# A change to a kernel

A Trainium2 kernel in raw Bass. Each change is traced through the code before it is run; then its result is given, and at the end why.

## The inputs

From the reference program:

~~~python
D_MODEL = 2048
BATCH = 1
SEQ = 256
DEPTH = 2
N_MIXERS = 2
HGRN_EXPAND = 128
HGRN_HEADS = D_MODEL // HGRN_EXPAND
HGRN_F_DIM = HGRN_HEADS * HGRN_EXPAND
HGRN_I_DIM = D_MODEL
HGRN_HEAD_I = HGRN_I_DIM // HGRN_HEADS
CHUNK = 64
CONV_WIDTH = 3
D_FF = 5632
EPS = 1e-6
N_HGRN = (DEPTH + 1) // 2
N_SC = DEPTH // 2
kernel_name = "hgrn2_shortconv_interleaved_trunk"
_drawn_inputs = setup_inputs
def setup_inputs(seed: int = 0) -> dict:
    key = jax.random.key(seed)
    ks = jax.random.split(key, 16)
    f32 = jnp.float32
    def w(k, shape, fan_in):
        return jax.random.normal(k, shape, f32) * (fan_in ** -0.5)
    def gain(k, shape):
        return 1.0 + 0.02 * jax.random.normal(k, shape, f32)
    return {
        "x": jax.random.normal(ks[0], (BATCH, SEQ, D_MODEL), f32),
        "norm_mix": gain(ks[1], (DEPTH, D_MODEL)),
        "norm_ffn": gain(ks[2], (DEPTH, D_MODEL)),
        "hgrn_w_in": w(ks[3], (N_HGRN, D_MODEL, 2 * HGRN_F_DIM + 2 * HGRN_I_DIM), D_MODEL),
        "hgrn_lb_table": 0.1 * jax.random.normal(ks[4], (DEPTH + 1, HGRN_F_DIM), f32),
        "hgrn_out_norm": gain(ks[5], (N_HGRN, HGRN_I_DIM)),
        "hgrn_w_out": w(ks[6], (N_HGRN, HGRN_I_DIM, D_MODEL), HGRN_I_DIM),
        "sc_w_in": w(ks[7], (N_SC, D_MODEL, 3 * D_MODEL), D_MODEL),
        "sc_conv": w(ks[8], (N_SC, CONV_WIDTH, D_MODEL), CONV_WIDTH),
        "sc_w_out": w(ks[9], (N_SC, D_MODEL, D_MODEL), D_MODEL),
        "ffn_w_up": w(ks[10], (DEPTH, D_MODEL, 2 * D_FF), D_MODEL),
        "ffn_conv": w(ks[11], (DEPTH, CONV_WIDTH, 2 * D_FF), CONV_WIDTH),
        "ffn_w_down": w(ks[12], (DEPTH, D_FF, D_MODEL), D_FF),
        "final_norm": gain(ks[13], (D_MODEL,)),
    }
def setup_inputs(seed=0):
    import zlib
    import numpy as np
    out = dict(_drawn_inputs(seed))
    spreads = {}
    factors = {'hgrn_lb_table': 7.612, 'hgrn_out_norm': 3.49, 'final_norm': 7.726, 'norm_ffn': 5.137}
    for name, (base, spread) in spreads.items():
        noise = np.random.default_rng([zlib.crc32(name.encode()), seed]).standard_normal(out[name].shape)
        drawn = base * np.exp(spread * noise) if base else spread * noise
        out[name] = __import__('jax').numpy.asarray(drawn.astype(out[name].dtype))
    for name, factor in factors.items():
        out[name] = (out[name] * factor).astype(out[name].dtype)
    return out
~~~

## The kernel

This version passes the check below. Parts that the changes do not touch are left out, as marked.

~~~python
from contextlib import ExitStack
import concourse.bass as bass
from concourse import mybir
F32 = mybir.dt.float32
F32R = mybir.dt.float32r
U8 = mybir.dt.uint8
ALU = mybir.AluOpType
ACT = mybir.ActivationFunctionType
P = 128
D = 2048
T = 256
FF = 5632
TAPS = 3
EPS = 1e-6
DT = D // P
FT = FF // P
HEADS = 16
TG = 4
GC = TG * P
KC = 2
KW = 4
TW = 2
GW = TW * P
RING = 4
STAGES = 2
SETS = 2
# ... lines 27 to 35 left out
class Phase:
    def __init__(self, before, n, groups, k_tiles, scales=0, corrects=True, parts=2, wide_group=None):
        self.n, self.groups, self.cpg, self.parts = n, groups, k_tiles // KC, parts
        self.cpi, self.api = groups * self.cpg, groups * parts
        self.wide_group = wide_group
        wide_parts = 0 if wide_group is None else parts
        self.scales, self.corrections = scales, self.api - wide_parts if corrects else 0
        self.c0 = before.c0 + before.n * before.cpi if before else 0
        self.a0 = before.a0 + before.n * before.api if before else 0
        self.scaled0 = before.scaled0 + before.n * before.scales if before else 0
        self.corr0 = before.corr0 + before.n * before.corrections if before else 0
        assert self.cpi % RING == 0 and self.c0 % RING == 0 and self.api % SETS == 0
    def wide(self, g):
        return self.parts == 1 or g == self.wide_group
    def steps(self, first, g):
        if self.wide(g):
            order = [(0, k) for k in range(self.cpg)]
# ... lines 53 to 59 stand in the diff
            order = [(part, k) for part in range(2) for k in range(self.cpg // 2)]
        last = self.cpg // (1 if self.wide(g) else self.parts) - 1
        return [(part, k, k == 0, k == last) for part, k in order]
    def runs(self, first, g, end):
        single = self.parts == 1 or self is HGRN_IN and first and g == 0
        paired = 0 if single else self.cpg - RUN if self is HGRN_OUT and first and g == 0 else end
        return [range(k, k + RUN) for k in range(0, paired, RUN)] + [range(k, k + 1) for k in range(paired, end)]
V_GROUP = 2
# ... lines 68 to 84 stand in the diff
S_RS_HGRN = 0
WARM = 16
S_HGRN = S_RS_HGRN + 1
LEVEL, OUTPUT = range(2)
PLAN = [(3, LEVEL, 0), (5, LEVEL, 1), (6, LEVEL, 2), (8, LEVEL, 3), (10, LEVEL, 4),
        (12, LEVEL, 5), (13, LEVEL, 6), (14, LEVEL, -1), (15, LEVEL, 7), (17, OUTPUT, 0)]
# ... lines 91 to 97 stand in the diff
S_RS_OUT = S_HGRN + HGRN_STAGES * HGRN_IN.n
S_RS_UP0 = S_RS_OUT + 1
S_DOWN = S_RS_UP0 + 1
# ... lines 101 to 108 stand in the diff
    if end > 2:
        with e.Fori(1, end) as i:
            body(i, False)
    elif end == 2:
        body(1, False)
    if peel_last:
        body(phase.n - 1, False)
def trunk(nc, x, parameters, hgrn_w_in, hgrn_w_out, sc_w_in, sc_w_out, ffn_w_up, ffn_w_down, final_norm, identity,
          level_masks, out):
    with ExitStack() as ctx:
        def sb(name, shape, dt=F32):
            return ctx.enter_context(nc.sbuf_tensor(name, shape, dt))
        def sem(name):
            return ctx.enter_context(nc.semaphore(name))
        with nc.sbuf_tensor("act", [P, FT, 2, T], F32R) as act:
            pass
        act_low = sb("act_low", [P, DT, 2, T], F32R)
        scratch_at = ExitStack()
        def scratch(name, shape, dt=F32):
            return scratch_at.enter_context(nc.sbuf_tensor(name, shape, dt))
        fpre = scratch("fpre", [P, TG, T])
        suf = scratch("suf", [P, TG, T])
        qh = scratch("qh", [P, TG, T])
        kh = scratch("kh", [P, TG, T])
        ql = scratch("ql", [P, 2, TG, P])
        kl = scratch("kl", [P, 2, TG, P])
        vt = scratch("vt", [P, TG, 2, P])
        a_diag = scratch("a_diag", [P, TG, 2, P])
        a_off = scratch("a_off", [P, TG, P])
        x_mirror = scratch("x_mirror", [P, DT, 2, P], F32R)
# ... lines 139 to 144 stand in the diff
        h_tok = scratch("h_tok", [P, T // P, D])
        final_w = scratch("final_w", [P, D])
        scratch_at.close()
        xn = sb("xn", [P, DT, 2, T], F32R)
        raw = sb("raw", [P, RING, KW, GW])
        w_parts = sb("w_parts", [P, RING, KW, 2, GW], F32R)
        corr = sb("corr", [P, TW, T])
        pad = sb("pad", [P, TG, T + TAPS - 1])
        ta = sb("ta", [P, TG, T])
        tb = sb("tb", [P, TG, T])
        sq_acc = sb("sq_acc", [P, 2, T])
        std = sb("std", [P, T + 2])
        rs = sb("rs", [P, T + 2])
        sq_tok = sb("sq_tok", [P, DT // TG, T // P])
# ... lines 159 to 167 left out
        acc = ctx.enter_context(nc.psum_tensor("acc", [P, SETS, TW, 2 * T], F32))
        side = ctx.enter_context(nc.psum_tensor("side", [P, STAGES, TG * T], F32))
        w_loaded = [sem(f"w_loaded{n}") for n in range(RING)]
# ... lines 171 to 174 left out
        x_loaded = [sem(f"x_loaded{n}") for n in range(DT // TG)]
# ... lines 176 to 180 left out
        hi_used = sem("hi_used")
        lo_used = sem("lo_used")
        acc_free = sem("acc_free")
        corr_ready = sem("corr_ready")
        scaled_ready = sem("scaled_ready")
# ... lines 186 to 202 left out
        mirror_ready = sem("mirror_ready")
        act_ready = sem("act_ready")
        var_ready = sem("var_ready")
        std_ready = sem("std_ready")
        gate_sig = sem("gate_sig")
        conv_ready = sem("conv_ready")
        silu_ready = sem("silu_ready")
        qk_ready = sem("qk_ready")
        product_ready = sem("product_ready")
        product_hi_ready = sem("product_hi_ready")
# ... lines 213 to 218 stand in the diff
        sq_tok_ready = sem("sq_tok_ready")
        first_block_done = sem("first_block_done")
        y_ready = sem("y_ready")
        y_scale = sem("y_scale")
        y_tok_ready = sem("y_tok_ready")
        y_last_ready = sem("y_last_ready")
        y_scaled = sem("y_scaled")
        y_stored = sem("y_stored")
# ... lines 227 to 237 stand in the diff
        def at(i, per, first):
            return i * per + first
        def rows_of(wide, w, k, part, col):
            if wide:
                return w[k * KC * P:(k + 1) * KC * P, bass.ds(col, GC)].rearrange("(k p) n -> p k n", p=P)
            return w[k * KW * P:(k + 1) * KW * P, bass.ds(col + part * GW, GW)].rearrange("(k p) n -> p k n", p=P)
        def raw_slot(wide, c):
            if wide:
                return raw[:, c % RING].rearrange("p a n -> p (a n)").rearrange("p (k n) -> p k n", k=KC)
            return raw[:, c % RING]
        @block.sync
        def _(sp):
            def move_h(m, a, q):
                src = turned_to[m % 2][a * QUARTER:(a + 1) * QUARTER].rearrange("p (b q n) -> p b q n", q=4, n=P)
# ... lines 252 to 262 stand in the diff
                                load_late_parameters()
                            sp.wait_ge(lo_ready, at(i, phase.cpi, c + 1))
                            sp.sem_inc(loads_begun, 1)
                            if first and phase is DOWN1:
                                for m, begin in enumerate(MOVE_H_AT):
                                    step = g * phase.cpg + kk - begin
                                    if step == 0:
                                        sp.wait_ge(h_turned, m + 1)
                                    if 0 <= step < 8:
                                        for q in range(step % 2 * 2, step % 2 * 2 + 2):
                                            move_h(m, step // 2, q)
                            if first and c == 0:
                                load_first(rows_of(phase.wide(g), w, k, part, column(i, g)))
                                continue
                            sp.dma_start(raw_slot(phase.wide(g), c), rows_of(phase.wide(g), w, k, part, column(i, g))) \
                                .then_inc(w_loaded[c % RING], 16)
                loop(sp, phase, body)
            def load_x(g):
                sp.dma_start(h[:, g * TG:(g + 1) * TG, :], x[:, g * TG:(g + 1) * TG, :]).then_inc(x_loaded[g], 16)
            def load_late_parameters():
                sp.dma_start(par[:, SC_CONV:], parameters[:, SC_CONV:]).then_inc(conv_par_loaded, 16)
                sp.dma_start(masks[:], level_masks).then_inc(masks_loaded, 16)
                sp.dma_start(ident[:], identity).then_inc(ident_loaded, 16)
            def load_first(rows):
                sp.dma_start(raw[:, 0, 0:KW // 2], rows[:, 0:KW // 2]).then_inc(first_rows_loaded, 16)
                sp.dma_start(raw[:, 0, KW // 2:], rows[:, KW // 2:]).then_inc(w_loaded[0], 16)
# ... lines 289 to 300 stand in the diff
                sp.dma_start(y[:, b, 2 * GC:3 * GC], y_tok[:, b, 2 * GC:3 * GC]).then_inc(y_stored, 16)
                sp.wait_ge(y_last_ready, b + 1)
                sp.dma_start(y[:, b, 3 * GC:], y_tok[:, b, 3 * GC:]).then_inc(y_stored, 16)
            sp.wait_ge(y_stored, 16 * 4 * (T // P))
        @block.gpsimd
        def _(pool):
            for t in (ones, sq_acc, pad):
                nc.gpsimd.memset(t[:], 1.0 if t is ones else 0.0).then_inc(inits, 1)
            nc.gpsimd.memset(sum_ones[:].bitcast(F32), 1.0).then_inc(inits, 1)
            nc.gpsimd.memset(a_diag[:], 0.0).then_inc(inits, 1)
        @block.scalar
        def _(act_e):
            act_e.dma_start(par[:, 0:SC_CONV], parameters[:, 0:SC_CONV]).then_inc(par_loaded, 16)
            act_e.dma_start(h[:, TW:TG, :], x[:, TW:TG, :]).then_inc(x_loaded[0], 16)
            def split(i, phase, c):
                act_e.wait_ge(w_loaded[c % RING], at(i, 4 * phase.cpi, 16 * (c // RING + 1)))
                act_e.wait_ge(hi_used, at(i, phase.cpi, c + 1))
                nc.scalar.activation(w_parts[:, c % RING, :, 0, :], raw[:, c % RING], ACT.Copy).then_inc(hi_ready, 1)
            def correction(i, phase, g, part, c):
                act_e.wait_ge(lo_used, at(i, phase.cpi, c + 1 + RING))
                a = g * phase.parts + part
                act_e.wait_ge(acc_free, at(i, phase.api, phase.a0 + a + SETS))
                nc.scalar.activation(corr[:], acc[:, a % SETS, :, T:], ACT.Copy).then_inc(corr_ready, 1)
            def values(i, b, c):
                if b == 0:
                    act_e.wait_ge(first_values_done, at(i, 1, 1))
                else:
                    act_e.wait_ge(lo_used, at(i, HGRN_IN.cpi, c + 1 + RING))
                nc.scalar.activation(vt[:, :, b, :], acc[:, b, 0, :].rearrange("p (j d) -> p j d", j=TG), ACT.Copy,
                                     scale=rs[:, T + b:T + b + 1]).then_inc(acc_free, 1)
            def phase_of(phase, pieces, peel_last=False, ahead=None):
                def body(i, first):
                    for g in range(phase.groups):
                        for kk, (part, _, _, ends) in enumerate(phase.steps(first, g)):
                            if ahead:
                                ahead(i, g, kk)
                            c = phase.c0 + g * phase.cpg + kk
                            last = isinstance(i, int) and i * phase.cpi + c + RING >= CHUNKS
                            if ends and g == phase.wide_group:
                                values(i, 0, c)
                            if not last:
                                split(i, phase, c + RING)
                            if ends and g == phase.wide_group:
                                values(i, 1, c)
                            elif ends and phase.corrections:
                                correction(i, phase, g, part, c)
                            pieces(i, first, g, kk)
                loop(act_e, phase, body, peel_last)
            def input_high_parts(g):
                act_e.wait_ge(x_loaded[g], 16)
                for part in range(TG // TW):
                    high_parts(g * TG + part * TW, NORM_MIX, TW).then_inc(input_hi_ready, 1)
            def root(n, width=T):
                act_e.wait_ge(var_ready, n + 1)
# ... lines 355 to 360 left out
            def residual(i, r, part, tile, weight):
                act_e.wait_ge(h_ready, at(i, 4, r + part + 1))
# ... lines 363 to 365 left out
            def residual_phase(phase, r0, weight, rs_n=None, carry=None):
                def pieces(i, first, g, kk):
                    if carry and first:
                        carry(g, kk)
                    if rs_n is not None and first and (g, kk) == (0, RS_AT):
                        root(rs_n)
                    part, _, _, ends = phase.steps(first, g)[kk]
                    tile = i * (2 * TG) + g * TG
                    if rs_n is not None and kk == phase.cpg - 1:
                        for part in range(phase.parts):
                            residual(i, r0 + g * phase.parts, part, tile, weight)
                    elif rs_n is None and ends:
                        residual(i, r0 + g * phase.parts, part, tile, weight)
                phase_of(phase, pieces)
            def up_phase(phase, n, rs_n):
# ... lines 381 to 389 stand in the diff
            act_e.wait_ge(par_loaded, 16)
            act_e.wait_ge(first_x_loaded, 16)
            high_parts(0, NORM_MIX, TW).then_inc(input_hi_ready, 1)
            act_e.wait_ge(first_rows_loaded, 16)
            act_e.wait_ge(hi_used, 1)
            nc.scalar.activation(w_parts[:, 0, 0:KW // 2, 0, :], raw[:, 0, 0:KW // 2], ACT.Copy).then_inc(first_rows_ready, 1)
            act_e.wait_ge(x_loaded[0], 16)
            high_parts(TW, NORM_MIX, TW).then_inc(input_hi_ready, 1)
            act_e.wait_ge(w_loaded[0], 16)
            nc.scalar.activation(w_parts[:, 0, KW // 2:, 0, :], raw[:, 0, KW // 2:], ACT.Copy).then_inc(hi_ready, 1)
            for c in range(1, RING):
# ... lines 401 to 403 left out
                if c == BOUND_AT:
                    act_e.wait_ge(lb_max_ready, 1)
                    nc.scalar.activation(lb_exp[:], lb_exp[:], ACT.Exp).then_inc(lb_exp_ready, 1)
            def output_steps(i, g, kk):
                if (g, kk) == (0, 0):
                    act_e.wait_ge(scaled_ready, at(i, HGRN_IN.scales, 3))
                    nc.scalar.activation(tb[:], ta[:], ACT.Sigmoid).then_inc(gate_sig, 1)
                if (g, kk) == (0, 3):
                    s = S_HGRN + HGRN_STAGES - 1
                    act_e.wait_ge(act_ready, at(i, 1, 1))
                    nc.scalar.activation(qh[:], side[:, s % STAGES].rearrange("p (j t) -> p j t", j=TG), ACT.Square) \
                        .then_inc(sq_ready, 1)
            def hgrn(i, first, g, kk):
                if first and g == 0 and kk in X_LATE:
                    input_high_parts(X_LATE[kk])
                if first and g == 0 and kk in SQUARES_AT:
                    n = SQUARES_AT.index(kk)
                    if n >= 2:
                        act_e.wait_ge(sq_sum, n - 1)
# ... lines 423 to 426 left out
                if first and g == 1 and kk % 2 == 1:
                    tiles = slice(kk // 2 * TG, (kk // 2 + 1) * TG)
                    act_e.wait_ge(xn_ready, (kk // 2 + 1) * 2)
# ... lines 430 to 433 left out
            def gates_and_products(i, g, kk):
                if (g, kk) in ((1, 0), (2, 0)):
                    act_e.wait_ge(scaled_ready, at(i, HGRN_IN.scales, g))
                    nc.scalar.activation(tb[:], ta[:], ACT.Sigmoid).then_inc(gate_sig, 1)
                n = (g - V_GROUP) * HGRN_IN.cpg + kk
                if n == PAIR_SPLIT:
                    act_e.wait_ge(product_ready, at(i, 2, 1))
                    nc.scalar.activation(pair_parts[:, 0], kl[:, 0].rearrange("p j t -> p (j t)"), ACT.Copy) \
                        .then_inc(product_hi_ready, 1)
                if n == OWN_HIGH:
                    act_e.wait_ge(product_ready, at(i, 2, 2))
# ... lines 445 to 452 left out
            def down(i, first, g, kk):
# ... lines 454 to 458 left out
                act_e.wait_ge(lo_used, DOWN0.c0 + (n + 1) * DOWN0.cpg + RING)
                if n:
                    act_e.wait_ge(stage_done, S_DOWN + n)
                for b in range(T // P):
                    o = nc.scalar.activation(sums[:, b], acc[:, (DOWN0.a0 + n) % SETS, b, :], ACT.Copy)
                o.then_inc(acc_free, 1)
# ... lines 465 to 473 left out
            def final(i, first, g, kk):
                if first and (g, kk) == (0, 0):
                    act_e.wait_ge(lo_used, DOWN1.c0 + RING)
                    act_e.dma_start(final_w[:], final_norm.partition_broadcast(P)).then_inc(final_w_loaded, 16)
# ... lines 478 to 484 left out
            def squares(n, b):
                act_e.wait_ge(sum_ready, n * (T // P) + b + 1)
# ... lines 487 to 489 left out
            def finish(b):
                act_e.wait_ge(var_ready, 6 + b)
                nc.scalar.activation(std[:, b:b + 1], std[:, b:b + 1], ACT.Sqrt).then_inc(std_ready, 1)
                act_e.wait_ge(y_ready, 2 * (T // P))
                act_e.wait_ge(y_scale, b + 1)
                for n in range(2):
                    y = y_tok[:, b, n * GC:(n + 1) * GC]
                    nc.scalar.activation(y, y, ACT.Copy, scale=rs[:, b:b + 1]).then_inc(y_scaled, 1)
                for n in range(2):
                    act_e.wait_ge(y_scaled, 2 * b + n + 1)
                    act_e.dma_start(out[0].rearrange("(b p) n -> p b n", p=P)[:, b, n * GC:(n + 1) * GC],
                                    y_tok[:, b, n * GC:(n + 1) * GC]).then_inc(y_stored, 16)
            phase_of(DOWN1, final, peel_last=True)
        @block.vector
        def _(dve):
# ... lines 505 to 515 left out
            def phase_of(phase, pieces, peel_last=False, ahead=None, into=None):
                def body(i, first):
                    links[2] = 0
                    for g in range(phase.groups):
                        for kk, (part, _, _, ends) in enumerate(phase.steps(first, g)):
                            c = phase.c0 + g * phase.cpg + kk
                            last = isinstance(i, int) and i * phase.cpi + c + RING >= CHUNKS
                            if ahead:
                                ahead(i, first, g, kk)
                            early = first and phase is HGRN_IN and g == 0
                            if early and ends:
                                corrected(i, phase, g, part, into(g))
                            if not last:
                                split(i, phase, c + RING)
                            if ends and phase.corrections and not early and g != phase.wide_group:
                                corrected(i, phase, g, part, into(g))
                            pieces(i, first, g, kk)
                    if first:
                        links[1] = links[2]
                    assert links[1] == links[2]
                links[1] = 0
                loop(dve, phase, body, peel_last)
                links[0] += phase.n * links[1]
                links[1] = links[2] = 0
            def split(i, phase, c):
                dve.wait_ge(hi_ready, at(i, phase.cpi, c + 1))
                dve.wait_ge(lo_used, at(i, phase.cpi, c + 1))
                v.tensor_tensor(w_parts[:, c % RING, :, 1, :], raw[:, c % RING],
                                w_parts[:, c % RING, :, 0, :].bitcast(F32), ALU.subtract).then_inc(lo_ready, 1)
# ... lines 545 to 549 left out
            def rms(n, stage, width=T):
# ... lines 551 to 555 left out
                v.sem_inc(stage_free, 1)
                dve.wait_ge(std_ready, n + 1)
                then(v.reciprocal(rs[:, 0:width], std[:, 0:width]))
            def corrected(i, phase, g, part, dst):
# ... lines 560 to 562 left out
                v.tensor_tensor(dst[:, part * TW:(part + 1) * TW, :], acc[:, a % SETS, :, 0:T], corr[:], ALU.add) \
                    .then_inc(acc_free, 1)
            def await_corrected(i, phase, g):
                dve.wait_ge(acc_free, at(i, phase.api, phase.a0 + (g + 1) * phase.parts + SETS))
            def scaled(i, phase, g, n, dst):
                await_corrected(i, phase, g)
                v.tensor_tensor(dst, dst, rs[:, None, 0:T].to_broadcast([P, TG, T]), ALU.mult) \
                    .then_inc(scaled_ready, 1)
            def await_scaled(i, phase, n):
                dve.wait_ge(scaled_ready, at(i, phase.scales, phase.scaled0 + n + 1))
# ... lines 573 to 586 left out
            def split_act(i, tile, src):
                dst = act[:, bass.ds(tile, TG), :, :]
                link(v.tensor_copy(dst[:, :, 0, :], src), i)
                v.tensor_tensor(dst[:, :, 1, :], src, dst[:, :, 0, :].bitcast(F32), ALU.subtract).then_inc(act_ready, 1)
            late = [0, 0]
            carried = []
# ... lines 593 to 609 left out
            def residual_phase(phase, r0, sq0, weight, rs_n=None, rs_stage=None, ahead=None):
                carry = carried.pop() if carried else None
                def pieces(i, first, g, kk):
# ... lines 613 to 621 left out
                    if rs_n is not None and kk == phase.cpg - 1:
                        await_corrected(i, phase, g)
                        link(v.tensor_tensor(tb[:], tb[:], rs[:, None, 0:T].to_broadcast([P, TG, T]), ALU.mult), i)
                        for part in range(phase.parts):
                            dst = h[:, bass.ds(tile + part * TW, TW), :]
                            v.tensor_tensor(dst, dst, tb[:, part * TW:(part + 1) * TW, :], ALU.add).then_inc(h_ready, 1)
                        for part in range(phase.parts):
                            dve.wait_ge(h_ready, at(i, 4, r + part + 1))
                            normed(i, phase, r, sq, part, tile, weight)
                    elif rs_n is None and ends:
                        a = g * phase.parts + part
                        c = phase.c0 + g * phase.cpg + kk
                        dst = h[:, bass.ds(tile + part * TW, TW), :]
                        dve.wait_ge(lo_used, at(i, phase.cpi, c + 1 + RING))
                        link(v.tensor_tensor(dst, dst, acc[:, a % SETS, :, 0:T], ALU.add), i)
                        v.tensor_tensor(dst, dst, acc[:, a % SETS, :, T:], ALU.add).then_inc(h_ready, 1)
                        dve.wait_ge(h_ready, at(i, 4, r + part + 1))
# ... lines 639 to 687 stand in the diff
                then(v.tensor_tensor(lb_max[:], lb_max[:], table[:, 2], ALU.max))
                v.tensor_tensor(lb_exp[:], table, lb_max[:, None, :].to_broadcast([P, 3, HEADS]), ALU.subtract) \
                    .then_inc(lb_max_ready, 1)
            def lower_bound_rest():
                dve.wait_ge(lb_exp_ready, 1)
                then(v.tensor_tensor(lb_max[:], lb_exp[:, 0], lb_exp[:, 1], ALU.add))
                then(v.tensor_tensor(lb_max[:], lb_max[:], lb_exp[:, 2], ALU.add))
                then(v.reciprocal(lb_max[:], lb_max[:]))
                then(v.tensor_tensor(lb[:], lb_exp[:, 0], lb_max[:], ALU.mult))
                then(v.tensor_scalar(one_less_lb[:], lb[:], -1.0, 1.0, ALU.mult, ALU.add))
            v.sem_inc(lo_ready, RING)
            v.sem_inc(acc_free, SETS)
            v.sem_inc(stage_free, STAGES)
# ... lines 701 to 718 left out
            def level_operands(i, m):
# ... lines 720 to 724 left out
                if n == 1:
                    link(v.tensor_tensor(q_to, halves(qh[:], n)[:, :, 1], pre[:, :, 1], ALU.mult), i)
                    v.tensor_tensor(kl[:, buf].rearrange("p j (w n) -> p (j w) n", n=n), q_to, halves(kh[:], n)[:, :, 0],
                                    ALU.mult).then_inc(product_ready, 1)
# ... lines 729 to 732 left out
                if n == P:
                    v.tensor_tensor(kl[:, buf], kh[:, :, 0:P], suf[:, :, 0:P], ALU.mult).then_inc(qk_ready, 1)
# ... lines 735 to 772 left out
            def late_link(i, ins):
                late[1] += 1
                ins.then_inc(late_chain, 1)
                dve.wait_ge(late_chain, at(i, late_links, late[1]))
            def output_steps(i, g, kk):
                if g:
                    return
                if kk == 0:
                    late[1] = 0
                    dve.wait_ge(stage_done, at(i, HGRN_STAGES, S_HGRN + HGRN_STAGES - 1))
                    v.sem_inc(stage_seen, 1)
# ... lines 784 to 787 left out
                if kk == 2:
# ... lines 789 to 797 left out
                    dst = act[:, bass.ds(i * TG, TG), :, :]
                    v.tensor_tensor(dst[:, :, 1, :], tb[:], dst[:, :, 0, :].bitcast(F32), ALU.subtract) \
                        .then_inc(act_ready, 1)
            def output_sums(i, g, kk):
# ... lines 802 to 804 left out
                v.sem_inc(stage_free, 1)
# ... lines 806 to 812 left out
            def hgrn(i, first, g, kk):
# ... lines 814 to 816 left out
                if first and g == 0 and kk in SQUARES_AT:
# ... lines 818 to 822 left out
                    if n_sq == DT // TG - 1:
                        v.sem_inc(sq_sum, 1)
# ... lines 825 to 827 left out
                    else:
                        v.sem_inc(sq_sum, 1)
# ... lines 830 to 846 left out
                if n == OWN_PRODUCT:
                    v.tensor_tensor(tb[:], qh[:], kh[:], ALU.mult).then_inc(product_ready, 1)
            def levels(i, first, g, kk):
# ... lines 850 to 853 left out
                if n == 0:
                    dve.wait_ge(gate_sig, at(i, 3, 2))
                    v.scalar_tensor_tensor(out=qh[:], in0=ta[:], scalar=float(P) ** -0.5, in1=tb[:],
                                           op0=ALU.mult, op1=ALU.mult).then_inc(qk_ready, 1)
# ... lines 858 to 864 left out
                for stage in done:
                    dve.wait_ge(stage_done, at(i, HGRN_STAGES, S_HGRN + stage + 1))
                    v.sem_inc(stage_seen, 1)
# ... lines 868 to 888 left out
            def turned_residual(n):
                s, r = S_DOWN + n, 8 + n * (TG // TW)
                dve.wait_ge(stage_done, s + 1)
                for part in range(TG // TW):
                    dst = h[:, n * TG + part * TW:n * TG + (part + 1) * TW, :]
# ... lines 894 to 896 left out
                v.sem_inc(stage_free, 1)
# ... lines 898 to 934 left out
            def final(i, first, g, kk):
# ... lines 936 to 939 left out
                if first and g * DOWN1.cpg + kk in TURN_H_AT:
                    m = TURN_H_AT.index(g * DOWN1.cpg + kk)
                    if m == 1:
                        dve.wait_ge(act_ready, 2 * (DT // TG) + UP0.n + UP1.n)
                    if m >= 2:
                        dve.wait_ge(h_moved[m % 2], 16 * 16)
                    v.transpose(turned_to[m % 2],
                                h[:, m * TG:(m + 1) * TG, :].rearrange("p j (b n) -> p b j n", n=QUARTER)).then_inc(h_turned, 1)
# ... lines 948 to 958 left out
                dve.wait_ge(hi_used, DOWN1.c0 + (n + 1) * DOWN1.cpg + RING)
                if n == 2:
                    for moved in h_moved:
                        dve.wait_ge(moved, 16 * 16 * 2)
# ... lines 963 to 966 left out
                for b in range(T // P):
                    dve.wait_ge(sum_ready, n * (T // P) + b + 1)
                    if b == T // P - 1:
                        v.sem_inc(acc_free, 1)
# ... lines 971 to 977 left out
            def finish(n, g, b, cols):
                if b == 0:
                    dve.wait_ge(first_block_done, 1)
                else:
                    dve.wait_ge(hi_used, CHUNKS + RING)
                v.tensor_tensor(features(y_tok[:, b, cols]), by_feature(h_tok[:, b, cols]),
                                features(acc[:, g % SETS, b, :]), ALU.add).then_inc(sum_ready, 1)
                dve.wait_ge(sq_tok_ready, n * (T // P) + b + 1)
                v.scalar_tensor_tensor(out=std[:, b:b + 1], in0=sq_tok[:, n, b:b + 1], scalar=1.0 / D,
                                       in1=sq_part[:, b:b + 1], op0=ALU.mult, op1=ALU.add).then_inc(var_ready, 1)
                dve.wait_ge(std_ready, 6 + b)
                v.reciprocal(rs[:, b:b + 1], std[:, b:b + 1]).then_inc(y_scale, 1)
# ... lines 990 to 992 left out
                v.tensor_scalar(y, y, rs[:, b:b + 1], None, ALU.mult).then_inc(y_tok_ready, 1)
                v.scalar_tensor_tensor(out=y_tok[:, b, cols], in0=y_tok[:, b, cols], scalar=rs[:, b:b + 1],
                                       in1=final_w[:, cols], op0=ALU.mult, op1=ALU.mult).then_inc(y_last_ready, 1)
            phase_of(DOWN1, final, True)
        @block.tensor
        def _(pe):
# ... lines 999 to 1017 left out
            def feature_highs(to, c, src, k, begin, second_half=None):
# ... lines 1019 to 1026 left out
                o.then_inc(hi_used, 1)
            def feature_lows(to, c, src, k, end):
# ... lines 1029 to 1033 left out
                o.then_inc(lo_used, 1)
# ... lines 1035 to 1049 left out
            def value_run(i, first, src, chunks, between):
                for b in range(T // P):
                    for c, k, begin, end in chunks:
                        if begin:
                            pe.wait_ge(acc_free, at(i, HGRN_IN.api, V_GROUP * HGRN_IN.parts + b + 1))
                        if b == 0:
                            pe.wait_ge(hi_ready, at(i, HGRN_IN.cpi, c + 1))
# ... lines 1057 to 1059 left out
                        if b:
                            high.then_inc(hi_used, 1)
                            value_lows(c, b, src, k, end).then_inc(lo_used, 1)
                            between(c)
                    if b == 0:
                        for c, k, begin, end in chunks:
                            pe.wait_ge(lo_ready, at(i, HGRN_IN.cpi, c + 1 + RING))
# ... lines 1067 to 1081 left out
            def last_chunks(to, c0, src, steps):
                for b in range(T // P):
                    for n, (_, k, begin, end) in enumerate(steps):
                        if b == 0:
                            pe.wait_ge(hi_ready, c0 + n + 1)
                            pe.wait_ge(lo_ready, c0 + n + 1 + RING)
                        low, high = wide_tokens(to, c0 + n, src, k, begin, end, [b])
                        if b:
                            low.then_inc(lo_used, 1)
                            high.then_inc(hi_used, 1)
# ... lines 1092 to 1096 left out
            def phase_of(phase, src, ready, ready0, per=1, rs=None, pieces=None, carry=None, rs_at=(0, RS_AT)):
# ... lines 1098 to 1104 left out
                def body(i, first):
                    for g in range(phase.groups):
# ... lines 1107 to 1109 left out
                        for run in phase.runs(first, g, phase.cpg - RING * ends_here):
                            if g == phase.wide_group:
                                c0 = phase.c0 + g * phase.cpg
# ... lines 1113 to 1116 left out
                            for kk in run:
# ... lines 1118 to 1120 left out
                                if begin:
                                    pe.wait_ge(acc_free, at(i, phase.api, phase.a0 + a + 1))
# ... lines 1123 to 1131 left out
                                if not halves:
                                    pe.wait_ge(hi_ready, at(i, phase.cpi, c + 1))
                                to = acc[:, a % SETS]
                                if phase.parts == 1:
                                    pe.wait_ge(lo_ready, at(i, phase.cpi, c + 1 + RING))
                                    low, high = wide_tokens(to, c, src, k, begin, end)
                                    low.then_inc(lo_used, 1)
                                    high.then_inc(hi_used, 1)
# ... lines 1140 to 1147 left out
                            for c, to, k, end in chunks:
                                pe.wait_ge(lo_ready, at(i, phase.cpi, c + 1 + RING))
# ... lines 1150 to 1154 left out
            pe.sem_inc(hi_used, RING)
            pe.sem_inc(lo_used, RING)
# ... lines 1157 to 1159 left out
            def output(i, g, kk):
                if (g, kk) != (0, 1):
                    return
                pe.wait_ge(acc_free, at(i, HGRN_IN.api, (V_GROUP + 1) * HGRN_IN.parts + SETS))
# ... lines 1164 to 1173 left out
            def hgrn(i, first, g, kk):
# ... lines 1175 to 1177 left out
                for s, (after, what, m) in enumerate(PLAN):
                    if n != after or what == OUTPUT:
                        continue
                    if what == LEVEL:
                        if m < 1:
                            parts, halves = (own_parts, 2) if m < 0 else (pair_parts, 1)
# ... lines 1184 to 1216 left out
def kernel(**inputs):
# ... lines 1218 to 1231 left out
    args = [nc.dram_tensor(k, a.shape, mybir.dt.from_np(a.dtype), kind="ExternalInput").ap() for k, a in arrays.items()]
    args.append(nc.dram_tensor("out", (1, T, D), F32, kind="ExternalOutput").ap())
    trunk(nc, *args)
    return run_bass_kernel_spmd(nc, [arrays], core_ids=[0]).results[0]["out"]
~~~

## The check

Each version is built for the chip and then run in the instruction-level simulator with its race detector on. The run must end, and the outputs must be finite and agree with the reference within bounds. A version can fail by a data race, a semaphore race, a deadlock, NaN or inf, wrong values, a read of memory that it has not written, or a refusal by the build. The simulator fills memory that was never written with NaN and refuses most reads of bytes that still belong to an earlier tile. The race detector takes semaphore waits and drains, with what follows from them, as order. Queue order serves between TensorE's matmuls and transposes, except in the row-tile case below; on another engine it does not order a compute instruction's write after an earlier compute instruction's read, whatever the distance. It also counts as data races, when nothing orders them, two engines on one PSUM bank and 32-partition quadrant, reads included; two matmuls from different row tiles of one tiling mode into one bank and quadrant; and two Pool instructions in which different Q7 cores both read or both write the same 16 partitions, the cores being counted from each operand's start partition. A wait on an engine's compute instruction covers its earlier compute instructions. Most reads of SBUF or PSUM bytes last written under another tensor's name are refused, padding included.

## Change 1, to the kernel above

~~~diff
--- before.py
+++ after.py
@@ -53,7 +53,7 @@
         elif first and g == 0 and self is HGRN_OUT:
             order = [(0, 0), (0, 1), (1, 0), (1, 1), (0, 2), (1, 2), (0, 3), (1, 3)]
         elif first and g == 0 and self is HGRN_IN:
-            order = [(part, k) for k in range(self.cpg // 2) for part in range(2)]
+            order = [(0, 0), (1, 0), (0, 1), (1, 1), (0, 2), (0, 3), (1, 2), (1, 3)]
         elif first and g == 0 and self.cpg == 8:
             order = [(0, 0), (0, 1), (1, 0), (0, 2), (1, 1), (0, 3), (1, 2), (1, 3)]
         else:
@@ -68,17 +68,17 @@
 PAIR_SPLIT, OWN_PRODUCT, OWN_HIGH, OWN_LOW = 1, 9, 10, 12
 HGRN_IN = Phase(None, 4, 4, DT, scales=3, wide_group=V_GROUP)
 HGRN_OUT = Phase(HGRN_IN, 2, 2, DT)
-UP0 = Phase(HGRN_OUT, 11, 2, DT, scales=2)
+UP0 = Phase(HGRN_OUT, 11, 2, DT, scales=2, corrects=False, parts=1)
 DOWN0 = Phase(UP0, 2, 2, FT, corrects=False, parts=1)
 SC_IN = Phase(DOWN0, 2, 6, DT, scales=6)
 SC_OUT = Phase(SC_IN, 2, 2, DT, corrects=False)
-UP1 = Phase(SC_OUT, 11, 2, DT, scales=2)
+UP1 = Phase(SC_OUT, 11, 2, DT, scales=2, corrects=False, parts=1)
 DOWN1 = Phase(UP1, 2, 2, FT, corrects=False, parts=1)
 CHUNKS = DOWN1.c0 + DOWN1.n * DOWN1.cpi
-X_LOADED_BEFORE = {2: 1, 4: 2, 6: 3}
+X_LOADED_BEFORE = {2: 1, 4: 2, 5: 3}
 LATE_PARAMETERS_BEFORE = 7
 X_BEFORE_SPLIT = {0: 0, 2: 1}
-X_LATE = {0: 2, 2: 3}
+X_LATE = {0: 2, 1: 3}
 BOUND_AT = 1
 SQUARES_AT = [1, 3, 4, 5]
 SQUARES_BY = [4, 8, 16, 24, 32]
@@ -91,7 +91,7 @@
 LEAD = 2
 TAKE_FIRST_AT = 13
 FOLD_AT = 3
-FOLD_OUT_AT = 5
+FOLD_OUT_AT = 4
 HGRN_STAGES = len(PLAN)
 RS_AT = 6
 LATE_RS_AT = 8
@@ -101,8 +101,10 @@
 S_RS_SC = S_DOWN + DT // TG
 S_RS_UP1, S_H = S_RS_SC + 1, S_RS_SC + 2
 QUARTER = P // 4
-TURN_H_AT = [3, 6, 17, 24]
-MOVE_H_AT = [12, 20, 28, 36]
+TURN_H_AT = [7, 11, 18, 28]
+MOVE_H_AT = [16, 24, 32, 40]
+MOVES = 16
+SCALED_AT, CONV_AT, SILU_AT, PRODUCT_AT, SPLIT_HIGH_AT, SPLIT_LOW_AT = 3, (4, 5), 6, 6, 8, 9
 def loop(e, phase, body, peel_last=False):
     body(0, True)
     end = phase.n - peel_last
@@ -139,6 +141,10 @@
         sq_mirror = scratch("sq_mirror", [P, P])
         sum_ones = scratch("sum_ones", [P, P], F32R)
         pair_parts = scratch("pair_parts", [P, 2, TG * P], F32R)
+        scratch_at.close()
+        scratch("under_turned", [P, (FT - DT - TG) * 2 * T])
+        turned = scratch("turned", [P, T // P, 4, P])
+        moved = scratch("moved", [P, T // P, 4, P])
         scratch_at.close()
         act_high = sb("act_high", [P, FT - DT, 2, T], F32R)
         h = sb("h", [P, DT, T])
@@ -213,6 +219,8 @@
         product_parts_ready = sem("product_parts_ready")
         first_values_done = sem("first_values_done")
         final_w_loaded = sem("final_w_loaded")
+        turned_ready = sem("turned_ready")
+        moved_in = sem("moved_in")
         h_turned = sem("h_turned")
         h_moved = [sem(f"h_moved{n}") for n in range(2)]
         sum_ready = sem("sum_ready")
@@ -227,11 +235,15 @@
         sums = tb[:].rearrange("p j t -> p (j t)").rearrange("p (b n) -> p b n", b=T // P)
         own_parts = act[:, DT - TG:DT].rearrange("p j n t -> p (j n t)").rearrange("p (n c) -> p n c", n=2)
         turned_to = [t.rearrange("p j t -> p (j t)")[:, 0:TG * T] for t in (pad[:], tb[:])]
+        def move(e, a, q):
+            e.dma_start(moved[q * QUARTER:(q + 1) * QUARTER, :, a, :], turned[a * QUARTER:(a + 1) * QUARTER, :, q, :]) \
+                .then_inc(moved_in, 16)
         def by_feature(t):
             return t.rearrange("p (a j f) -> p j a f", a=4, f=QUARTER)
         def features(t):
             return t.rearrange("p (j a f) -> p j a f", a=4, f=QUARTER)
         y_tok = h[:].rearrange("p j t -> p (j t)").rearrange("p (b n) -> p b n", b=T // P)
+        moved_groups = {UP0: 0, UP1: UP0.n * UP0.groups}
         block = ctx.enter_context(nc.Block())
         def mirrored(tokens):
             return tokens[..., ::-1]
@@ -252,11 +264,20 @@
                 first = m * GC + a * P
                 sp.dma_start(h_tok[q * QUARTER:(q + 1) * QUARTER, :, first:first + P], src[:, :, q, :]) \
                     .then_inc(h_moved[m % 2], 16)
-            def stream(phase, w, column):
+            def move_half(i, phase, g):
+                sp.wait_ge(turned_ready, at(i, phase.groups, moved_groups[phase] + g + 1))
+                for a in (2, 3):
+                    for q in range(4):
+                        move(sp, a, q)
+            def stream(phase, w, column, up=None):
                 def body(i, first):
                     for g in range(phase.groups):
                         for kk, (part, k, _, _) in enumerate(phase.steps(first, g)):
                             c = phase.c0 + g * phase.cpg + kk
+                            if up is phase and kk == phase.cpg - 1 and (g or not first):
+                                move_half(i if g else i - 1, phase, 1 - g)
+                            if up and up is not phase and first and (g, kk) == (0, up.cpg - 1):
+                                move_half(up.n - 1, up, up.groups - 1)
                             if first and phase is HGRN_IN and g == 0 and kk in X_LOADED_BEFORE:
                                 load_x(X_LOADED_BEFORE[kk])
                             if first and phase is HGRN_IN and (g, kk) == (0, LATE_PARAMETERS_BEFORE):
@@ -289,12 +310,12 @@
             sp.dma_start(h[:, 0:TW, :], x[:, 0:TW, :]).then_inc(first_x_loaded, 16)
             stream(HGRN_IN, hgrn_w_in[0], lambda i, g: i * GC + [D, 0, 2 * D, 3 * D][g])
             stream(HGRN_OUT, hgrn_w_out[0], lambda i, g: i * (2 * GC) + g * GC)
-            stream(UP0, ffn_w_up[0], lambda i, g: i * GC + g * FF)
-            stream(DOWN0, ffn_w_down[0], lambda i, g: i * (2 * GC) + g * GC)
+            stream(UP0, ffn_w_up[0], lambda i, g: i * GC + g * FF, UP0)
+            stream(DOWN0, ffn_w_down[0], lambda i, g: i * (2 * GC) + g * GC, UP0)
             stream(SC_IN, sc_w_in[0], lambda i, g: i * (2 * GC) + (g // 3) * GC + [D, 2 * D, 0][g % 3])
             stream(SC_OUT, sc_w_out[0], lambda i, g: i * (2 * GC) + g * GC)
-            stream(UP1, ffn_w_up[1], lambda i, g: i * GC + g * FF)
-            stream(DOWN1, ffn_w_down[1], lambda i, g: i * (2 * GC) + g * GC)
+            stream(UP1, ffn_w_up[1], lambda i, g: i * GC + g * FF, UP1)
+            stream(DOWN1, ffn_w_down[1], lambda i, g: i * (2 * GC) + g * GC, UP1)
             y = out[0].rearrange("(b p) n -> p b n", p=P)
             for b in range(T // P):
                 sp.wait_ge(y_tok_ready, b + 1)
@@ -381,9 +402,14 @@
                 def pieces(i, first, g, kk):
                     if first and (g, kk) == (0, RS_AT):
                         root(rs_n)
-                    if (g, kk) == (1, 2):
+                    if (g, kk) == (1, SILU_AT):
                         act_e.wait_ge(conv_ready, at(i, 1, n + 1))
                         nc.scalar.activation(ta[:], ta[:], ACT.Silu).then_inc(silu_ready, 1)
+                    if kk == phase.cpg - 1:
+                        act_e.wait_ge(turned_ready, at(i, phase.groups, moved_groups[phase] + g + 1))
+                        for a in (0, 1):
+                            for q in range(4):
+                                move(act_e, a, q)
                 phase_of(phase, pieces)
             act_e.wait_ge(inits, 1)
             nc.scalar.activation(std[:, 0:1], ones[:, 0:1], ACT.Copy)
@@ -639,49 +665,70 @@
                         v.sem_inc(acc_free, 1)
                         normed(i, phase, r, sq, part, tile, weight)
                 phase_of(phase, pieces, ahead=ahead, into=lambda g: tb)
+            def turn_group(i, phase, g):
+                a = phase.a0 + g
+                dve.wait_ge(hi_used, at(i, phase.cpi, phase.c0 + (g + 1) * phase.cpg + RING))
+                dve.wait_ge(lo_used, at(i, phase.cpi, phase.c0 + (g + 1) * phase.cpg + RING))
+                for b in range(T // P):
+                    o = v.transpose(turned[:, b], acc[:, a % SETS, b, :].rearrange("p (j q f) -> p q j f", q=4, f=QUARTER))
+                o.then_inc(turned_ready, 1)
+                dve.wait_ge(turned_ready, at(i, phase.groups, moved_groups[phase] + g + 1))
+                v.sem_inc(acc_free, 1)
+            def scaled_moved(i, phase, g, dst):
+                group = moved_groups[phase] + g + 1
+                dve.wait_ge(moved_in, at(i, phase.groups * MOVES * 16, group * MOVES * 16))
+                by_block = [P, T // QUARTER, TG, QUARTER]
+                v.tensor_tensor(dst.rearrange("p j (s t) -> p s j t", t=QUARTER),
+                                moved[:].rearrange("p b a (j t) -> p (b a) j t", j=TG),
+                                rs[:, 0:T].rearrange("p (s t) -> p s t", t=QUARTER)[:, :, None, :].to_broadcast(by_block),
+                                ALU.mult).then_inc(scaled_ready, 1)
             def up_phase(phase, n, rs_n, rs_stage, conv):
                 late_links = 7
                 late_base = late[0]
-                def late_steps(i, g, kk):
+                u = pad[:, :, TAPS - 1:]
+                def late_steps(i, step):
                     def late_link(ins):
                         late[1] += 1
                         ins.then_inc(late_chain, 1)
                         dve.wait_ge(late_chain, at(i, late_links, late_base + late[1]))
-                    if g or kk > 4:
-                        return
-                    if kk == 0:
+                    dst = act[:, bass.ds(i * TG, TG), :, :]
+                    if step == SCALED_AT:
                         late[1] = 0
+                        scaled_moved(i, phase, 1, u)
+                    elif step == CONV_AT[0]:
                         await_scaled(i, phase, 1)
                         convolve(late_link, tb, conv + FT + i * TG, 2 * FT, (0, 1))
-                    elif kk == 1:
+                    elif step == CONV_AT[1]:
                         late_link(convolve(late_link, tb, conv + FT + i * TG, 2 * FT, (2, 3)))
-                    elif kk == 2:
+                    elif step == PRODUCT_AT:
                         dve.wait_ge(silu_ready, at(i, 1, n + 1))
                         late_link(v.tensor_tensor(tb[:], ta[:], tb[:], ALU.mult))
-                    elif kk == 3:
-                        late_link(v.tensor_copy(act[:, bass.ds(i * TG, TG), 0, :], tb[:]))
-                    else:
-                        dst = act[:, bass.ds(i * TG, TG), :, :]
+                    elif step == SPLIT_HIGH_AT:
+                        late_link(v.tensor_copy(dst[:, :, 0, :], tb[:]))
+                    elif step == SPLIT_LOW_AT:
                         v.tensor_tensor(dst[:, :, 1, :], tb[:], dst[:, :, 0, :].bitcast(F32), ALU.subtract) \
                             .then_inc(act_ready, 1)
                         assert late[1] == late_links
+                def turns(i, first, g, kk):
+                    if kk == phase.cpg - 1:
+                        turn_group(i, phase, g)
                 def pieces(i, first, g, kk):
                     if first and (g, kk) == (0, FOLD_AT):
                         fold_squares(rs_n)
                     if first and (g, kk) == (0, RS_AT):
                         rms(rs_n, rs_stage)
                     if not first:
-                        late_steps(i - 1, g, kk)
-                    if kk == phase.cpg - 1:
-                        scaled(i, phase, g, g, pad[:, :, TAPS - 1:])
-                    if (g, kk) == (1, 0):
+                        late_steps(i - 1, g * phase.cpg + kk)
+                    if (g, kk) == (1, SCALED_AT):
+                        scaled_moved(i, phase, 0, u)
+                    if (g, kk) == (1, CONV_AT[0]):
                         await_scaled(i, phase, 0)
                         convolve(lambda ins: link(ins, i), ta, conv + i * TG, 2 * FT, (0, 1))
-                    if (g, kk) == (1, 1):
+                    if (g, kk) == (1, CONV_AT[1]):
                         convolve(lambda ins: link(ins, i), ta, conv + i * TG, 2 * FT, (2, 3)).then_inc(conv_ready, 1)
-                phase_of(phase, pieces, into=lambda g: pad[:, :, TAPS - 1:])
+                phase_of(phase, pieces, ahead=turns)
                 late[0] += late_links * phase.n
-                carried.append(lambda g, kk: late_steps(phase.n - 1, g, kk))
+                carried.append(lambda g, kk: late_steps(phase.n - 1, kk) if g == 0 else None)
             def lower_bound():
                 table = par[:, LB:LB + 3 * HEADS].rearrange("p (r h) -> p r h", r=3)
                 then(v.tensor_tensor(lb_max[:], table[:, 0], table[:, 1], ALU.max))
~~~

### Trace

1. The hunks in order.
 - HGRN_IN's first group order becomes (0,0),(1,0),(0,1),(1,1),(0,2),(0,3),(1,2),(1,3).
 - UP0 and UP1 become `corrects=False, parts=1`. `X_LOADED_BEFORE` and `X_LATE` load and split x group 3 one step sooner. `FOLD_OUT_AT` goes from 5 to 4.
 - `TURN_H_AT` becomes [7, 11, 18, 28] and `MOVE_H_AT` becomes [16, 24, 32, 40]. Step constants and `MOVES` are new.
 - `turned` and `moved` overlay part of act; semaphores `turned_ready` and `moved_in` are new.
 - Helper `move`, SP `move_half`, and `up` arguments to `stream` are added.
 - ACT moves Silu to step 6 and issues 8 moves per group.
 - DVE gets `turn_group`, `scaled_moved` and re-timed late steps.

2. First-group order of HGRN_IN. Part 0 now ends at kk=5. ACT at kk=5 splits chunk 9, which needs chunk 5's `hi_used`, then corrects. DVE waits for that before splitting chunk 9. The PE needs chunk 5's low half, which DVE made at its kk=1. x group 3 is loaded before chunk 5, and SP gets there once chunk 1 is split. ACT reads it at kk=1 behind `act_e.wait_ge(x_loaded[g], 16)`. No cycle appears in the printed lines. The use of `FOLD_OUT_AT` is left out.

3. Counts for UP phases. cpg=8, cpi=16, api=2, corrections=0. `api % SETS` is 0. `turn_group` adds one `acc_free` per group, so 2 per iteration, which matches api. It follows a wait on its own `turned_ready`, so the transposes have finished reading the banks.

4. Layout arithmetic. The transpose gives turned[32a+f, b, q, 32j+t] = acc[32a+t, b, 128j+32q+f]. `move` puts that at moved[32q+f, b, a, 32j+t]. `scaled_moved` merges (b a) into s, so token 32s+t of feature 128j+32q+f lands in `dst`. That is the feature layout `pad` had. The `rs` view is [P, 8, 4, 32], the same as the other two operands. A transpose reads PSUM and writes SBUF as fp32, both open to VectorE.

5. Space and overlay. `under_turned` is 24*512*4 = 48 KiB, so `turned` (4 KiB) and `moved` (4 KiB) lie on act tiles 40..43. Only iteration 10 of an UP phase writes those tiles, at late steps 8 and 9. `scaled_moved` at step 3 has waited for all moves, and `await_scaled` at step 4 covers its read of `moved`. The hgrn scratch ends at 55 KiB, so the end of `x_mirror`, `sq_mirror`, `sum_ones` and `pair_parts` share these bytes. The first transpose comes after group 0's `rms` at step 6; the reader lines of `sum_ones` are left out. Each byte of `turned` and `moved` is written under its own name before its read.

6. Can group G+1 overwrite `turned` under the moves of G? DVE waits `moved_in` >= 256*(G+1) at step 3 of the next group, before it transposes at step 7. All 16 DMAs of G must have reached their full counts. Group G+1's moves cannot begin until after that wait, so no early increments fill it. Can its moves overwrite `moved` under the scaling? They follow a `turned_ready` increment issued behind `await_scaled`. That closes both.

7. Does SP's half arrive in time? SP issues `move_half` for G before loading chunk 7 of G+1. DVE at step 3 of G+1 splits exactly chunk 7, then waits `moved_in`. SP only needs `turned_ready`, given at step 7 of G. For the last group, the DOWN stream does it at (0, 7) with value at(10, 2, 2)=22, the total of UP0. UP1 starts at 22. No cycle there.

8. WAR on pad, ta and tb. The last convolve of group 0 in UP only raises `conv_ready`. The own-engine wait on `turned_ready` at (1,7) covers it before pad is rewritten at the next (0,3). The last reader of tb at step 9 is covered the same way.

9. New turn positions in DOWN1. m=0 writes pad at 7, after the late convolve at 4 and 5. m=1 writes tb at 11, behind `act_ready` >= 8+11+11 = 30, whose last increment is late step 9. m=2 at 18 waits for `h_moved[0]` at 256. SP issues those moves at its chunks 16..23, and chunk 23 needs chunk 19 split, while DVE has split 22. m=3 at 28 needs the moves at 24..31, which need chunk 27 split; DVE has split 32. These are satisfiable.

10. New move positions in DOWN1. SP's condition is `if first and phase is DOWN1`, with `step = g * phase.cpg + kk - begin` and `if 0 <= step < 8`. cpg is 44/2 = 22 and there are 2 groups, so g*22+kk runs 0..43 in the body with first true. For begin 16, 24 and 32, step 7 falls at 23, 31 and 39: all inside. For begin 40, step runs only 0..3, at 40..43. Steps 4..7 would need 44..47. The old value 36 ended exactly at 43.

11. Could the second iteration issue the remainder? DOWN1's n is 2, and the peeled or ordinary second body passes first as False in `loop`. The block is skipped. No other printed line calls `move_h` in the SP stream, and the diff leaves this loop alone. So m=3 issues 4 steps * 2 = 8 DMAs, a=0 and 1 only.

12. Consequence. `h_moved[1]` receives 16*16 = 256 from m=1 and 8*16 = 128 from m=3, in total 384. DVE `final` has `if n == 2: for moved in h_moved: dve.wait_ge(moved, 16 * 16 * 2)`, that is 512. `h_moved[0]` does reach 512; `h_moved[1]` never passes 384. DVE stops there, and `sum_ready` and `y_tok_ready` stop with it.

13. Weighing. The UP rewrite traces clean in layout, ordering and counts in the printed lines. The missing moves are certain on every schedule, and the 512 wait stands before any use of h_tok's missing part, so wrong values are not reached. A race in unseen lines remains possible but nothing printed points to it. The forecast is a hang in DOWN1 at DVE's wait on `h_moved[1]`.

Verdict before the run: it deadlocks (chance of passing: 3 in 100).

### Result

The version deadlocked.

~~~text
DeadlockException: Deadlock detected!
simulate(): machine quiescent with 12 timeline(s) still parked — deadlock:
  The program has branches, so an instruction said to be still to come may never run.
  Core 0: DVE is stuck at I-7306 (TensorTensor, kernel.py:1022): h_moved1 (Sem157) is 384 and must be >= 512. Everything found on this core that adds to it has run; SP I-1883 (DMACopy, kernel.py:265) is the last in program order.
  Core 0: PL is stuck at I-15328 (EventSemaphore, just after kernel.py:331): barrier_Pool_Activation_PE_DVE_SP_gather (Sem96) is 0 and must be >= 4. SP I-15325 (Drain, just after kernel.py:324) would add 1, but comes 33 instructions after I-1976, where SP is stuck; 3 more instructions would add to it.
  Core 0: PE is stuck at I-15063 (EventSemaphore, just before kernel.py:1125): hi_ready (Sem116) is 798 and must be >= 799. ACT I-4042 (Activation, kernel.py:339) would add 1, but comes 3 instructions after I-4037, where ACT is stuck; 17 more instructions would ad
~~~

## Trying a fix

Steps 10 to 12 found this fault: `h_moved1` at 384 against 512 is the half of m=3 that `MOVE_H_AT` 40 leaves no steps for. The begin must be at most 36, so 40 becomes 36; lowering the 512 would leave `h_tok` incomplete.

~~~diff
--- before.py
+++ after.py
@@ -103,5 +103,5 @@
 QUARTER = P // 4
 TURN_H_AT = [7, 11, 18, 28]
-MOVE_H_AT = [16, 24, 32, 40]
+MOVE_H_AT = [16, 24, 32, 36]
 MOVES = 16
 SCALED_AT, CONV_AT, SILU_AT, PRODUCT_AT, SPLIT_HIGH_AT, SPLIT_LOW_AT = 3, (4, 5), 6, 6, 8, 9
~~~

Steps 36 to 43 issue all 16 moves of m=3, so `h_moved1` reaches 512. Its transpose at DVE step 28 needs only moves through SP step 31, so `h_turned` 4 at step 36 closes no cycle. Moves of m=2 and m=3 share steps 36 to 39, but use different sources, columns and semaphores. The remaining risk is a fault after the old stop, in the output tail, which this change leaves alone. Chance of passing: 88 in 100.

The patched version passed the check.

The run confirms that m=3 at 36 issues all its moves, that the 512 wait is met, and that the output tail behind it passes; the patched version was not run on a chip. The patch cures the fault. It gives up one number of the change, the last move position, and makes m=2 and m=3 share four steps. Starting all four moves four steps earlier is another place to mend, untested here. No other hunk was tested alone.

## Why change 1 failed

The rule is code arithmetic: a window of 8 steps that only the body with `first` true runs must begin no later than the last index less 7, and the full total must be issued for the final wait. Before the change, the last begin was 36, whose window just fitted. A chip would hang too: the DMAs are never issued, and no increment can meet the wait.

The trace in hindsight. The forecast was right. Steps 10 to 12 decided it.

Step 2 is false in "SP gets there once chunk 1 is split". `load_x` for kk=5 stands before chunk 5's own `lo_ready` wait. The last such wait passed is chunk 4's, at 5 = RING + 1, so chunk 0 split is enough. Its finding of no cycle is unharmed.

Step 5 rested on left-out reader lines for `sum_ones`, and step 2 left the use of `FOLD_OUT_AT` open. The patched version keeps the overlay, the UP rewrite, the new first-group order and `FOLD_OUT_AT` at 4, which settles those doubts for the checker.

To carry over. When start positions of work spread over loop steps are moved, add the window length less one to each start and see that the sum is at most the last index the guarded body reaches, then recount the semaphore total against its final wait.
